# A change to a kernel

A Trainium2 kernel in raw Bass. Each change is traced through the code before it is run; then its result is given, and at the end why.

## The inputs

From the reference program:

~~~python
D_MODEL = 1024
BATCH = 1
SEQ = 256
DEPTH = 2
ATTN_HEADS = 8
ATTN_HEAD_DIM = 64
ATTN_V_DIM = 2 * ATTN_HEAD_DIM
ATTN_WIDTH = ATTN_HEADS * ATTN_V_DIM
Q_BLOCK = 128
NUM_BUCKETS = 32
MAX_DISTANCE = 128
SSM_INNER = 2 * D_MODEL
SSM_HEAD_DIM = 64
SSM_HEADS = SSM_INNER // SSM_HEAD_DIM
SSM_GROUPS = 4
SSM_STATE = 128
SSM_CONV = 5
SSM_CHUNK = 128
SSM_CONV_CH = SSM_INNER + 2 * SSM_GROUPS * SSM_STATE
MOE_GROUPS = 4
MOE_EXPERTS_PER_GROUP = 8
MOE_EXPERTS = MOE_GROUPS * MOE_EXPERTS_PER_GROUP
MOE_TOPK = 2
MOE_FF = 512
MOE_BLOCK = 128
Q_COLS = ATTN_HEADS * 2 * ATTN_HEAD_DIM
K_COLS = ATTN_HEADS * 2 * ATTN_HEAD_DIM
V_COLS = ATTN_WIDTH
Z_COLS = SSM_INNER
XBC_COLS = SSM_CONV_CH
DT_COLS = 2 * SSM_HEADS
GATE_COLS = D_MODEL
SPLITS = list(np.cumsum([Q_COLS, K_COLS, V_COLS, Z_COLS, XBC_COLS, DT_COLS, GATE_COLS]))
IN_COLS = Q_COLS + K_COLS + V_COLS + Z_COLS + XBC_COLS + DT_COLS + 2 * GATE_COLS
RMS_EPS = 1e-6
_drawn_inputs = setup_inputs
def setup_inputs(seed: int = 0) -> dict:
    key = jax.random.key(seed)
    ks = jax.random.split(key, 26)
    f32 = jnp.float32
    L = DEPTH
    def nrm(k, shape, scale):
        return jax.random.normal(k, shape, f32) * scale
    dt0 = jnp.exp(jax.random.uniform(ks[9], (L, 2, SSM_HEADS), f32, math.log(1e-3), math.log(1e-1)))
    return {
        "x": nrm(ks[0], (BATCH, SEQ, D_MODEL), 1.0),
        "norm1_g": 1.0 + nrm(ks[1], (L, D_MODEL), 0.02),
        "w_in": nrm(ks[2], (L, D_MODEL, IN_COLS), D_MODEL ** -0.5),
        "qk_norm_g": 1.0 + nrm(ks[3], (L, 2, ATTN_HEAD_DIM), 0.02),
        "lambda_qk": nrm(ks[4], (L, 4, ATTN_HEAD_DIM), 0.1),
        "attn_head_norm_g": 1.0 + nrm(ks[5], (L, ATTN_V_DIM), 0.02),
        "rel_bias": nrm(ks[6], (NUM_BUCKETS, ATTN_HEADS), 0.5),
        "conv_w": nrm(ks[7], (L, SSM_CONV, SSM_CONV_CH), SSM_CONV ** -0.5),
        "conv_b": nrm(ks[8], (L, SSM_CONV_CH), 0.02),
        "dt_bias": dt0 + jnp.log(-jnp.expm1(-dt0)),
        "a_log": jnp.log(jax.random.uniform(ks[10], (L, 2, SSM_HEADS), f32, 1.0, 16.0)),
        "d_skip": 1.0 + nrm(ks[11], (L, SSM_HEADS), 0.1),
        "ssm_norm_g": 1.0 + nrm(ks[12], (L, SSM_INNER), 0.02),
        "w_attn_out": nrm(ks[13], (L, ATTN_WIDTH, D_MODEL), ATTN_WIDTH ** -0.5),
        "w_ssm_out": nrm(ks[14], (L, SSM_INNER, D_MODEL), SSM_INNER ** -0.5),
        "w_out": nrm(ks[15], (L, D_MODEL, D_MODEL), D_MODEL ** -0.5),
        "norm2_g": 1.0 + nrm(ks[16], (L, D_MODEL), 0.02),
        "w_router_group": nrm(ks[17], (L, D_MODEL, MOE_GROUPS), D_MODEL ** -0.5),
        "b_router_group": nrm(ks[18], (L, MOE_GROUPS), 0.01),
        "w_router_expert": nrm(ks[19], (L, D_MODEL, MOE_EXPERTS), D_MODEL ** -0.5),
        "b_router_expert": nrm(ks[20], (L, MOE_EXPERTS), 0.01),
        "w_exp_gate": nrm(ks[21], (L, MOE_EXPERTS, D_MODEL, MOE_FF), D_MODEL ** -0.5),
        "w_exp_up": nrm(ks[22], (L, MOE_EXPERTS, D_MODEL, MOE_FF), D_MODEL ** -0.5),
        "w_exp_down": nrm(ks[23], (L, MOE_EXPERTS, MOE_FF, D_MODEL), MOE_FF ** -0.5),
    }
def setup_inputs(seed=0):
    import zlib
    import numpy as np
    out = dict(_drawn_inputs(seed))
    spreads = {}
    factors = {'b_router_group': 3.927}
    for name, (base, spread) in spreads.items():
        noise = np.random.default_rng([zlib.crc32(name.encode()), seed]).standard_normal(out[name].shape)
        drawn = base * np.exp(spread * noise) if base else spread * noise
        out[name] = jnp.asarray(drawn.astype(out[name].dtype))
    for name, factor in factors.items():
        out[name] = (out[name] * factor).astype(out[name].dtype)
    return out
~~~

## The kernel

This version passes the check below. Parts that the changes do not touch are left out, as marked.

~~~python
from contextlib import ExitStack
import numpy as np
import concourse.bass as bass
from concourse import mybir
F32 = mybir.dt.float32
F32R = mybir.dt.float32r
BF16 = mybir.dt.bfloat16
I32 = mybir.dt.int32
ALU = mybir.AluOpType
ACT = mybir.ActivationFunctionType
AX = mybir.AxisListType.X
P = 128
D = 1024
DEPTH = 2
TT = 2
KD = D // P
COLS = 512
HEADS, HD = 8, 64
SSM_HEADS, SSM_GROUPS, STATE = 32, 4, 128
GH = SSM_HEADS // SSM_GROUPS
INNER = 2 * D
CONV = 5
EXPERTS, GROUPS, PER_GROUP, FF = 32, 4, 8, 512
CAP = 64
PAIRS = PER_GROUP // 2
ALL_PAIRS = EXPERTS // 2
HALF = 4 * 64
QUARTERS = 4
HALVES = EXPERTS // 4
PASSES = TT * P // CAP
BUCKETS = 32
LOGITS = GROUPS + EXPERTS
# ... lines 33 to 35 left out
EPS = 1e-6
BIG = 1e30
SHARED = 5 * SSM_HEADS + GROUPS + EXPERTS + 4 * HD
# ... lines 39 to 45 stand in the diff
FB = XB + 6
CHUNKS = 8
HIGHS = 4
SLOT = KD * COLS
XBC0 = 3 * D + INNER
DT0 = XBC0 + INNER + 2 * SSM_GROUPS * STATE
GA0 = DT0 + 2 * SSM_HEADS
GM0 = GA0 + D
XT = INNER // P
BC = 2 * SSM_GROUPS
CT = XT + BC
ATT = HEADS * TT
UNITS_SCAN = TT * SSM_GROUPS
FEED = (("v1", FB, -1, 5), ("ga", FB + 1, 5, 10), ("gm", FB + 2, 10, ATT))
REST = (FB + 3) * CHUNKS
# ... lines 61 to 71 left out
def bucket_onehot():
    width = 2 * TT * P
    oh = np.zeros((BUCKETS, width), np.float32)
    for j in range(width - 1):
        oh[int(bucket(np.array(TT * P - 1 - j))), j] = 1.0
    return oh
# ... lines 78 to 85 stand in the diff
def mixer_fills():
    f = [(("hT", k), 4 + k % 4) for k in range(KD)]
    for b in range(PB):
# ... lines 89 to 99 left out
    for c in range(CT + 3):
        if c < CT:
            f.append((("x", c), c % 4))
        if 0 <= c - 3 < XT + SSM_GROUPS:
            f.append((("xT", c - 3), 4 + c % 4))
    for i in range(ATT + 2):
        j, q = i // 2, i % 2
        if i >= 2:
# ... lines 108 to 115 stand in the diff
            f.append((("y", j - 1), 3))
        if 0 <= i - 1 < ATT:
            f.append((("aT", i - 1), 1))
        for name, _, k in feed(i):
            if k == CHUNKS - 1:
                f += [((name, 0, t), 2 * t) for t in range(TT)]
        if q == 0 and i < ATT:
            f.append((("st", j), 3))
    f += [(("ga", 1, t), 2 * t) for t in range(TT)]
    f += [(("gm", 1, t), 1 + 2 * t) for t in range(TT)]
# ... lines 126 to 136 left out
    f += [(("xg", 0, i), b) for i, b in enumerate((7, 2, 5, 6))]
# ... lines 138 to 187 left out
    for key, bank in fills:
# ... lines 189 to 210 left out
    def up(self, ph):
        ph.made[self] = ph.made.get(self, 0) + 1
        return self.sem, self.step
    def made(self, ph):
        return self.at(ph, ph.made[self])
def encoder(nc, x, columns, shared, w_router, w_dt, w_mix, rel_bias, w_exp_gate, w_exp_up, w_exp_down, out):
# ... lines 217 to 220 left out
    with ExitStack() as ctx:
# ... lines 222 to 228 left out
        WORDS = 6 * SLOT + 4 * D + 2 * D + 3 * 2 * D + 4 * D + HEADS * 384 + 4 * D + 1024 + UNITS_SCAN * P + 8 * TT * EXPERTS + 8 * P + (KD + 5 * TT) * 2 * SSM_HEADS
# ... lines 230 to 233 left out
        def region(words):
            at = top[0]
            top[0] += words
            return at
        def view(at, *shape, dt=F32):
            n = int(np.prod(shape))
            views[0] += 1
            v = nc.alloc_sbuf_tensor_at(f"view{views[0]}", [P, n], dt, offset=at_bytes + 4 * at)[:, :]
            if len(shape) == 2:
                return v.rearrange("p (a b) -> p a b", b=shape[1])
            if len(shape) == 3:
                return v.rearrange("p (a b c) -> p a b c", b=shape[1], c=shape[2])
            if len(shape) == 4:
                return v.rearrange("p (a b c d) -> p a b c d", b=shape[1], c=shape[2], d=shape[3])
            return v
        slot_at = [region(SLOT) for _ in range(6)]
        r_h, r_g, r_bt, r_m = region(2 * D), region(2 * D), region(HEADS * 384), region(1024)
# ... lines 251 to 258 stand in the diff
        hTl = view(slot_at[3], KD, TT * P, dt=F32R)
        high = view(slot_at[3] + 2048, HIGHS, COLS, dt=F32R)
        Z = view(slot_at[4], TT, INNER)
        BCT = view(slot_at[5], BC, TT * P)
        Btok = view(slot_at[5] + 2048, TT, SSM_GROUPS * STATE)
        qkn = view(slot_at[5] + 3072, TT, COLS)
        ybuf = view(slot_at[5] + 3072, 2, COLS)
        hTh = view(r_h, KD, TT * P, dt=F32R)
        XN = view(r_xn, TT, D)
        YA = view(r_xn, TT, D)
        qT = view(r_q, HEADS, TT * P)
        kT = view(r_k, HEADS, TT * P)
        V = view(r_v, TT, D)
        yaTh, yaTl = (view(r, HEADS, TT * P, dt=F32R) for r in (r_q, r_k))
        S = view(r_q, TT, PER_GROUP * CAP, dt=F32R)
# ... lines 274 to 288 stand in the diff
        sq = view(r_w, 2 * D)
        acc = view(r_w, 3, TT * P)
        us = view(r_w + 768, 3, TT * P)
        lg = view(r_w, 2, 2, TT * P)
        at_ = view(r_w + 1024, 2, TT * P)
        atT = view(r_w + 1536, 2, TT * P)
# ... lines 295 to 304 stand in the diff
        dtwh, dtwl = (view(r, KD, 2 * SSM_HEADS, dt=F32R) for r in r_lm)
        r_dtw, r_dtm = region(KD * 2 * SSM_HEADS), region(5 * TT * 2 * SSM_HEADS)
        dtw = view(r_dtw, KD, 2 * SSM_HEADS)
        dtm = view(r_dtm, 5, TT, 2 * SSM_HEADS)
        Gm = view(r_dtw, TT * P, dt=F32R)
        S2 = [view(r, TT, HALF, dt=F32R) for r in (r_dtm, r_rt)]
        assert top[0] == WORDS
        stb = sb("stb", [P, COLS])
# ... lines 313 to 315 left out
        wr = sb("wr", [P, KD, GROUPS + EXPERTS])
# ... lines 317 to 324 left out
        dec = sb("dec", [P, EXPERTS])
        maskh = sb("maskh", [P, TT, EXPERTS], BF16)
# ... lines 327 to 337 left out
        o_lq = o_rb + GROUPS + EXPERTS
        bc_dt, bc_al, bc_d, bc_rb = (bc[:, a:b] for a, b in ((0, o_al), (o_al, o_d), (o_d, o_rb), (o_rb, o_lq)))
        bc_lq = bc[:, o_lq:].rearrange("p (a b) -> p a b", b=HD)
# ... lines 341 to 348 stand in the diff
        tmp = [Mt[:, i * 128:(i + 1) * 128].rearrange("p (a b) -> p a b", b=64) for i in range(8)]
        rt = view(r_rt, 8 * TT * EXPERTS).rearrange("p (a t e) -> p a t e", t=TT, e=EXPERTS)
        Xd = view(r_rt, COLS)
# ... lines 352 to 356 left out
        rk = sb("rk", [P, TT, EXPERTS])
        gw = sb("gw", [P, TT, EXPERTS])
        sb_logit = sb("logit", [P, TT, LOGITS + PADS])
        l40 = sb("in_group", [P, TT, EXPERTS + PADS])
        top8 = sb("top8", [P, 2, TT, 8])
        needles = sb("needles", [P, 2, TT, 8])
        found_g = view(r_rt, TT, GROUPS + PADS)
        found_e = view(r_rt + 64, TT, EXPERTS + PADS)
# ... lines 365 to 369 left out
        ring_loads = [len(range(s, BLOCKS, RING)) if s < RING else 0 for s in range(SLOTS)]
        loaded = [sig(f"loaded{s}", ring_loads[s] + sum(parts_of(n) for n in range(ORDER.index(s), 6 * ALL_PAIRS, SLOTS)), 0,
# ... lines 372 to 377 left out
        over_drained = list(zip(*(in_layers(f"over_drained{b}", 0, UNIT_FILLS[b], credit=1) for b in range(8))))
# ... lines 379 to 383 left out
        high_ready = sig("high_ready", BLOCKS * CHUNKS, 0)
        low_ready = sig("low_ready", BLOCKS * CHUNKS, 0)
        chunk_used = sig("chunk_used", CHUNKS_COUNTED, 0)
        tile_high = sig("tile_high", 2 * KD + HEADS + XT, 0)
# ... lines 388 to 443 left out
        def fill(ph, *key):
            bank, n = ph.plan(key)
            sem_ = fills(ph)[bank].up(ph)
            assert ph.made[fills(ph)[bank]] == n, key
            return sem_
        def full(ph, *key):
            bank, n = ph.plan(key)
            return fills(ph)[bank].at(ph, n)
# ... lines 452 to 454 left out
        def free(ph, *key):
            bank, n = ph.plan(key)
            return drains(ph)[bank].at(ph, n - 1)
        def drain(ph, *key):
            bank, _ = ph.plan(key)
            return drains(ph)[bank].up(ph)
        def out_of(ph, *key):
            bank, n = ph.plan(key)
            return drains(ph)[bank].at(ph, n)
# ... lines 464 to 477 stand in the diff
        def all_passed(eng, of, ph):
            for b in range(8):
                eng.wait_ge(*of[b].at(ph, of[b].mixer if ph.unit is None else of[b].unit))
            eng.sem_inc(s_anchor, 1)
        def bank(ph, *key):
            return PS[:, ph.plan(key)[0], :]
# ... lines 484 to 488 left out
        def highs(chunk):
            h = (high2 if chunk >= REST + HIGHS else high)[:, chunk % HIGHS, :]
# ... lines 491 to 502 left out
        def _(sp):
# ... lines 504 to 509 left out
            def vectors(l, ph):
                def lr(a):
                    return a[ds(l, 1)]
                for dst, src in (
                    (bc[:, :], lr(shared).to_broadcast([P, SHARED])),
                    (wr[:, :, :].rearrange("p k c -> p (k c)"), lr(w_router).rearrange("a p c -> p (a c)")),
                ):
                    sp.dma_start(dst, src).then_inc(*small_in.up(ph))
# ... lines 518 to 522 left out
            def layer(l, last):
                ph = Phase(l)
                def lr(a):
                    return a[ds(l, 1)]
                blocks = [w_mix[ds(l * BLOCKS + b, 1)].rearrange("a p f -> p (a f)") for b in range(BLOCKS)]
# ... lines 528 to 538 stand in the diff
                def load_part(n, part, parts, signal=None):
                    slot, width = ORDER[n % SLOTS], SLOT // parts
                    cols = slice(part * width, (part + 1) * width)
                    src = (w_exp_gate, w_exp_up, w_exp_down)[n % 6 // 2][ds(l * EXPERTS + 2 * (n // 6) + n % 2, 1)]
                    to = (slot4 if n % 6 // 2 == 2 else slot8)[slot]
                    sp.dma_start(to.rearrange("p k f -> p (k f)")[:, cols], src.rearrange("a p f -> p (a f)")[:, cols]
                                 ).then_inc(*(signal or loaded[slot]).up(ph))
                def used(n):
                    j, kind = n // 6, n % 6 // 2
                    return full(ph, *(("g", j), ("u", j), ("y2", j, 1))[kind])
                for i, src in enumerate(blocks):
# ... lines 550 to 556 left out
                    sp.dma_start(slot8[i % RING].rearrange("p k c -> p (k c)"), src).then_inc(*loaded[i % RING].up(ph))
# ... lines 558 to 568 left out
                    if i == FB + 5:
                        sp.wait_ge(*out_of(ph, "sc", ATT - 1))
                        sp.wait_ge(*full(ph, "y", UNITS_SCAN - 1))
                        load(0, 0, 0)
                    if i == FB + 7:
                        sp.wait_ge(*full(ph, "gm", 1, 1))
# ... lines 575 to 600 left out
                for n in range(SLOTS + 4, 6 * ALL_PAIRS - 6):
                    sp.wait_ge(*used(n - SLOTS))
# ... lines 603 to 610 left out
                for kind in (0, 1, 2):
                    first = 6 * (ALL_PAIRS - 1) + 2 * kind
                    for n in (first, first + 1):
                        sp.wait_ge(*used(n - SLOTS))
# ... lines 615 to 626 left out
            def gate(ph, j, s):
                sp.dma_start(slot8[4 + s].rearrange("p k f -> p (k f)"), w_exp_gate[expert(ph, j, s)].rearrange("a p f -> p (a f)")
                             ).then_inc(*over_loaded[ph.layer][4 + s].up(ph))
            def up(ph, j, s):
                sp.dma_start(slot8[s].rearrange("p k f -> p (k f)"), w_exp_up[expert(ph, j, s)].rearrange("a p f -> p (a f)")
                             ).then_inc(*over_loaded[ph.layer][s].up(ph))
            def down(ph, j, s):
                sp.dma_start(slot4[2 + s].rearrange("p k f -> p (k f)"), w_exp_down[expert(ph, j, s)].rearrange("a p f -> p (a f)")
# ... lines 635 to 646 left out
                for j in range(PAIRS):
                    pair(ph, j)
            channel_vectors(0, Phase(0))
# ... lines 650 to 657 stand in the diff
            sp.wait_ge(s_out, 16 * 2 * TT)
        @block.tensor
        def _(pe):
# ... lines 661 to 669 left out
            def keep_busy(count):
                for _ in range(count):
                    pe.matmul(PS[:, 3, :], identb[:, :], maskb[:, 0:1, :].to_broadcast([P, 4, P]),
                              start=True, stop=True, skip_group_check=True)
            def bridge(count):
                for _ in range(count):
                    pe.matmul(PS[:, 3, :], ident[:, :], ones[:, :].unsqueeze(1).to_broadcast([P, 4, P]),
                              start=True, stop=True, skip_group_check=True)
            def transpose2(ph, src, key):
                pe.wait_ge(*free(ph, *key))
                for t in range(TT):
                    ins = pe.transpose(bank(ph, *key)[:, t * P:(t + 1) * P], src(t), ident[:, :])
                ins.then_inc(*fill(ph, *key))
            def part_product(ph, keys, chunk, k, last, xh, xl):
                if k == 0:
                    for key in keys:
                        pe.wait_ge(*free(ph, *key))
                pe.wait_ge(*low_ready.at(ph, chunk + 1))
                for t, key in enumerate(keys):
# ... lines 689 to 693 left out
                    if k == last:
                        ins.then_inc(*fill(ph, *key))
# ... lines 696 to 705 left out
            def layer(l):
# ... lines 707 to 718 left out
                def qk_transpose(b):
                    for t in range(TT):
                        pe.wait_ge(*out_of(ph, "p", b, t))
                        pe.wait_ge(*free(ph, "qkT", b, t))
# ... lines 723 to 725 left out
                        ins.then_inc(*fill(ph, "qkT", b, t))
                for b in range(PB):
# ... lines 728 to 732 left out
                    if b == 2:
                        pe.wait_ge(*dtwl_ready.at(ph, 1))
                        pe.wait_ge(*free(ph, "dtT"))
# ... lines 736 to 740 left out
                        ins.then_inc(*fill(ph, "dtT"))
                        qk_transpose(1)
                    if b == 3:
                        pe.wait_ge(*out_of(ph, "dtT"))
                        pe.wait_ge(*free(ph, "dt"))
# ... lines 746 to 748 left out
                        ins.then_inc(*fill(ph, "dt"))
                    if b == 5:
                        pe.wait_ge(*a_ready.at(ph, 1))
                        pe.wait_ge(*free(ph, "ac"))
# ... lines 753 to 758 left out
                        ins.then_inc(*fill(ph, "ac"))
                    if b == 7:
                        pe.wait_ge(*parts_ready.at(ph, 1))
                        pe.wait_ge(*free(ph, "cum"))
# ... lines 763 to 768 left out
                        ins.then_inc(*fill(ph, "cum"))
                for c in range(CT + 3):
                    if c < CT:
                        pe.wait_ge(*free(ph, "x", c))
                        o = bank(ph, "x", c)[:, 0:TT * P]
                        for half in range(2):
# ... lines 775 to 782 left out
                            ins.then_inc(*(fill(ph, "x", c) if half else chunk_used.up(ph)))
                    e = c - 3
                    if 0 <= e < XT + SSM_GROUPS:
                        src = us[:, e % 3, :] if e < XT else BCT[:, e - XT, :]
                        pe.wait_ge(*u_ready.at(ph, e + 1))
                        pe.wait_ge(*free(ph, "xT", e))
# ... lines 789 to 791 left out
                        ins.then_inc(*fill(ph, "xT", e))
# ... lines 793 to 796 left out
                def decay_sums(i):
                    j, q = i // 2, i % 2
                    c, g = j // SSM_GROUPS, j % SSM_GROUPS
                    pe.wait_ge(*free(ph, "D", j, q))
# ... lines 801 to 812 left out
                    ins.then_inc(*fill(ph, "D", j, q))
                def scores(i):
                    h, qt = i // 2, i % 2
                    pe.wait_ge(*free(ph, "sc", i))
# ... lines 817 to 822 left out
                    ins.then_inc(*fill(ph, "sc", i))
# ... lines 824 to 826 left out
                def next_gate(k):
                    part_product(ph, [("ga", 1, t) for t in range(TT)], REST + k, k, CHUNKS - 1, hTh, hTl)
# ... lines 829 to 832 left out
                for e in range(XT, XT + SSM_GROUPS):
                    pe.wait_ge(*out_of(ph, "xT", e))
                for i in range(ATT + 2):
                    j, q = i // 2, i % 2
                    c, g = j // SSM_GROUPS, j % SSM_GROUPS
                    cs = slice(c * P, (c + 1) * P)
                    if i >= 2:
# ... lines 840 to 842 left out
                        pe.wait_ge(*free(ph, "o", e))
                        for t in range(TT):
                            ins = pe.matmul(bank(ph, "o", e)[:, 0:P], atT[:, e % 2, t * P:(t + 1) * P],
                                            V[:, t, h * P:(h + 1) * P], start=(t == 0), stop=(t == TT - 1))
                        ins.then_inc(*fill(ph, "o", e))
                    if i < ATT:
# ... lines 849 to 861 stand in the diff
                        pe.matmul(bank(ph, "off", j), BCT[:, SSM_GROUPS + g, cs], stb[:, :],
                                  start=True, stop=True).then_inc(*fill(ph, "off", j))
                    if q == 0 and 1 <= j <= UNITS_SCAN:
                        e = j - 1
                        pe.wait_ge(*M_ready.at(ph, 2 * j))
                        pe.wait_ge(*free(ph, "y", e))
                        for h in range(GH):
                            hc = ((e % SSM_GROUPS) * GH + h) * 64
                            ins = pe.matmul(bank(ph, "y", e)[:, h * 64:(h + 1) * 64], M[:, h, :],
                                            Xtok[:, e // SSM_GROUPS, hc:hc + 64], start=True, stop=True)
                        ins.then_inc(*fill(ph, "y", e))
                    if i == ATT:
                        next_gate(0)
                    if 0 <= i - 1 < ATT:
                        e = i - 1
                        pe.wait_ge(*at_ready.at(ph, e + 1))
                        pe.wait_ge(*free(ph, "aT", e))
# ... lines 879 to 881 left out
                        ins.then_inc(*fill(ph, "aT", e))
# ... lines 883 to 885 left out
                    if q == 0 and i < ATT:
                        pe.wait_ge(*xd_ready.at(ph, j + 1))
                        pe.wait_ge(*free(ph, "st", j))
                        pe.matmul(bank(ph, "st", j), Btok[:, 1 - c, g * P:(g + 1) * P], Xd[:, :],
                                  start=True, stop=True).then_inc(*fill(ph, "st", j))
# ... lines 891 to 894 left out
                pe.wait_ge(*z_done.at(ph, UNITS_SCAN))
# ... lines 896 to 925 left out
                def logits(k):
                    if k == 0:
                        pe.wait_ge(*free(ph, "lg"))
# ... lines 929 to 940 left out
                product(ph, both("wo", 1), FB + 12, 1, mgTh, mgTl, behind=first_rows)
                for k in range(KD // 2, KD):
                    row_transposes(k)
# ... lines 944 to 950 stand in the diff
                pe.matmul(PS[:, 1, 0:32], tris[:, :], msk[:, 0, :], start=True, stop=True)
                pe.matmul(PS[:, 1, 32:64], tris[:, :], msk[:, 1, :], start=True, stop=False)
                pe.matmul(PS[:, 1, 32:64], onesb[:, :], msk[:, 0, :], start=False, stop=True)
                pe.matmul(PS[:, 1, 64:96], onesb[:, :], msk[:, 0, :], start=True, stop=False)
                pe.matmul(PS[:, 1, 64:96], onesb[:, :], msk[:, 1, :], start=False, stop=True
                          ).then_inc(*fill(ph, "rank"))
                keep_busy(5)
# ... lines 958 to 967 left out
            def scatter(ph, j, t):
                for n in range(2):
                    pe.wait_ge(*out_of(ph, "y2", j, n))
                    pe.wait_ge(*out_of(ph, "G", j))
                    pe.wait_ge(*free(ph, "s", j, t, n))
                    o, pick_t = bank(ph, "s", j, t, n), Gm[:, t * P:(t + 1) * P]
                    pe.matmul(o, pick_t, yeh[:, n, :], start=True, stop=False)
                    pe.matmul(o, pick_t, yel[:, n, :], start=False, stop=True
                              ).then_inc(*fill(ph, "s", j, t, n))
            def put_back(ph, j, n):
# ... lines 978 to 981 left out
                for t in range(TT):
                    pe.wait_ge(*free(ph, "s", j, t, n))
                    o, pick_t = bank(ph, "s", j, t, n), Gm[:, t * P:(t + 1) * P]
                    pe.matmul(o, pick_t, high_rows, start=True, stop=False)
                    pe.matmul(o, pick_t, low_rows, start=False, stop=True).then_inc(*fill(ph, "s", j, t, n))
            def first_pass(ph):
                def gather(h, i):
# ... lines 989 to 991 left out
                    pe.wait_ge(*free(ph, *key))
# ... lines 993 to 998 left out
                    ins.then_inc(*fill(ph, *key))
# ... lines 1000 to 1008 left out
                for i in range(4):
                    pe.wait_ge(*free(ph, "xg", 0, i))
# ... lines 1011 to 1016 left out
                for i in range(4):
                    first_gather(i, 1, XNl).then_inc(*fill(ph, "xg", 0, i))
                def turned_selection(j):
# ... lines 1020 to 1022 left out
                    pe.wait_ge(*free(ph, "G", j))
# ... lines 1024 to 1029 left out
                    ins.then_inc(*fill(ph, "G", j))
                for j in range(ALL_PAIRS):
                    h, at = j // 2, (j % 2) * 2 * CAP
                    for kind, name in enumerate(("g", "u")):
                        if j < ALL_PAIRS - 1:
                            pe.wait_ge(*here(ph, j, kind, 0))
                            pe.wait_ge(*here(ph, j, kind, 1))
                        pe.wait_ge(*free(ph, name, j))
                        for k in range(KD):
                            if kind == 0 and j % 2 == 0 and k % 2 == 0:
                                pe.wait_ge(*out_of(ph, "xg", h, k // 2))
                            if j == ALL_PAIRS - 1 and k % 2 == 0:
                                pe.wait_ge(*tail_loaded[kind][k // 2].at(ph, 2))
# ... lines 1043 to 1049 stand in the diff
                        ins.then_inc(*fill(ph, name, j))
                        if kind == 0:
                            if j:
# ... lines 1053 to 1060 left out
                    pe.wait_ge(*free(ph, "hh", j))
                    for k in range(FF // P):
                        ins = pe.transpose(PS[:, 2, k * P:(k + 1) * P], hh[:, k * P:(k + 1) * P], ident[:, :])
                    ins.then_inc(*fill(ph, "hh", j))
                    if j:
                        turned_selection(j)
                    if gathered(j):
                        gather(h + 1, 1)
                    pe.wait_ge(*out_of(ph, "hh", j))
# ... lines 1070 to 1076 stand in the diff
                    if j < ALL_PAIRS - 1:
                        for e in range(2):
                            pe.wait_ge(*here(ph, j, 2, e))
                        for n in range(2):
                            pe.wait_ge(*free(ph, "y2", j, n))
# ... lines 1082 to 1085 left out
                    else:
                        for n in range(2):
                            pe.wait_ge(*free(ph, "y2", j, n))
# ... lines 1089 to 1099 left out
            def unit(ph):
                pe.wait_ge(*over_S[ph.layer].at(ph, 1))
                for k in range(KD):
                    pe.wait_ge(*free(ph, "xg", k))
# ... lines 1104 to 1107 left out
                    ins.then_inc(*fill(ph, "xg", k))
# ... lines 1109 to 1111 left out
                for j in range(PAIRS):
                    for name, first in (("g", 4), ("u", 0)):
                        pe.wait_ge(*over_loaded[ph.layer][first].at(ph, j + 1))
                        pe.wait_ge(*over_loaded[ph.layer][first + 1].at(ph, j + 1))
                        pe.wait_ge(*free(ph, name, j))
# ... lines 1117 to 1121 left out
                        ins.then_inc(*fill(ph, name, j))
# ... lines 1123 to 1125 left out
                    pe.wait_ge(*free(ph, "hh", j))
                    for k in range(FF // P):
                        ins = pe.transpose(PS[:, 2, k * P:(k + 1) * P], hh[:, k * P:(k + 1) * P], ident[:, :])
                    ins.then_inc(*fill(ph, "hh", j))
                    if j:
                        scatter(ph, j - 1, 1)
                    pe.wait_ge(*free(ph, "G", j))
# ... lines 1133 to 1137 left out
                    ins.then_inc(*fill(ph, "G", j))
# ... lines 1139 to 1141 left out
                    for n in range(2):
                        pe.wait_ge(*free(ph, "y2", j, n))
# ... lines 1144 to 1149 left out
                        ins.then_inc(*fill(ph, "y2", j, n))
# ... lines 1151 to 1156 left out
        def _(act):
# ... lines 1158 to 1161 left out
            def cast(ph, first, count):
                for chunk in range(first, first + count):
                    b, c = divmod(chunk, CHUNKS)
                    if c == 0:
                        act.wait_ge(*loaded[b % RING].at(ph, b // RING + 1))
                    if chunk == REST + HIGHS:
                        act.wait_ge(*M_ready.at(ph, 2 * UNITS_SCAN))
                        act.wait_ge(*full(ph, "st", UNITS_SCAN - 1))
                    if chunk >= HIGHS:
                        act.wait_ge(*chunk_free(ph, chunk))
                    nc.scalar.activation(highs(chunk), weights(slot8, chunk), ACT.Copy).then_inc(*high_ready.up(ph))
# ... lines 1173 to 1176 left out
            def layer(l):
# ... lines 1178 to 1205 left out
                for b in range(PB):
                    nxt = (b + 1) * CHUNKS
                    cast(ph, nxt, 2)
                    if b == 1:
                        act.wait_ge(*dtw_in.at(ph, 1))
                        nc.scalar.activation(dtwh.rearrange("p k h -> p (k h)"), dtw.rearrange("p k h -> p (k h)"),
                                             ACT.Copy).then_inc(*dtwh_ready.up(ph))
# ... lines 1213 to 1254 left out
                    if b == 7:
                        act.wait_ge(*full(ph, "cum"))
                        nc.scalar.activation(cumT.rearrange("p c d l -> p (c d l)"), PS[0:3 * SSM_HEADS, 6, :],
                                             ACT.Copy).then_inc(*drain(ph, "cum"))
                for c in range(CT + 3):
# ... lines 1260 to 1274 left out
                    if 0 <= e < XT + SSM_GROUPS:
                        dst = Xtok[:, :, e * P:(e + 1) * P] if e < XT else Btok[:, :, (e - XT) * P:(e - XT + 1) * P]
                        act.wait_ge(*full(ph, "xT", e))
                        nc.scalar.activation(dst, bank(ph, "xT", e)[:, 0:TT * P].rearrange("p (t c) -> p t c", t=TT),
                                             ACT.Copy).then_inc(*drain(ph, "xT", e))
                for i in range(ATT + 2):
                    j, q = i // 2, i % 2
                    c, g = j // SSM_GROUPS, j % SSM_GROUPS
                    if i >= 2:
                        e = i - 2
                        act.wait_ge(*full(ph, "o", e))
                        nc.scalar.activation(YA[:, e % 2, (e // 2) * P:(e // 2 + 1) * P], bank(ph, "o", e)[:, 0:P],
                                             ACT.Copy, scale=small[:, 24 + 2 * (e % 2):25 + 2 * (e % 2)]
                                             ).then_inc(*drain(ph, "o", e))
                    if i < ATT:
                        if i >= 2:
                            act.wait_ge(*M_ready.at(ph, i - 1))
                        act.wait_ge(*full(ph, "D", j, q))
                        if i == 0:
                            act.wait_ge(*bias_ready.at(ph, 1))
                        for d, to in enumerate((Lms[i % 2], PS[:, 5, :])):
                            for n in range(4):
                                hc = d * SSM_HEADS + g * GH + q * 4 + n
                                ns = slice(n * P, (n + 1) * P)
# ... lines 1299 to 1308 stand in the diff
                        if e >= 2:
                            act.wait_ge(*full(ph, "o", e - 2))
                        nc.scalar.activation(atT[:, e % 2, :], bank(ph, "aT", e)[:, 0:TT * P], ACT.Copy
# ... lines 1312 to 1319 left out
                    for name, b, k in (() if i else tuple(feed(-1))) + tuple(feed(i)):
                        cast(ph, b * CHUNKS + k + HIGHS, 1)
                        if k == CHUNKS - 1:
                            for t in range(TT):
                                dst = {"v1": V[:, t, COLS:], "ga": ga0[:, t, :], "gm": gm0[:, t, :]}[name]
                                act.wait_ge(*full(ph, name, 0, t))
                                nc.scalar.activation(dst, bank(ph, name, 0, t), ACT.Copy
                                                     ).then_inc(*drain(ph, name, 0, t))
                    if i < ATT and q == 0:
# ... lines 1329 to 1331 left out
                        nc.scalar.activation(stb[:, :], bank(ph, "st", j), ACT.Copy).then_inc(*drain(ph, "st", j))
                cast(ph, REST + 4, 2)
# ... lines 1334 to 1336 left out
                cast(ph, REST + 6, 6)
                def sigmoid(name, to):
                    for t in range(TT):
                        act.wait_ge(*full(ph, name, 1, t))
                        nc.scalar.activation(to[:, t, :], bank(ph, name, 1, t), ACT.Sigmoid
                                             ).then_inc(*drain(ph, name, 1, t))
                sigmoid("ga", sga[1])
                for c in range(CHUNKS):
                    cast(ph, REST + 12 + c, 1)
# ... lines 1346 to 1363 stand in the diff
                    high_of(ph, yaTh[:, h, :], ("yT", h), small[:, 12:13])
                cast(ph, REST + 44, 22)
                for k in range(KD // 2):
                    high_of(ph, mgTh[:, k, :], ("gT", k))
                cast(ph, REST + 66, 6)
                for k in range(KD // 2, KD):
                    high_of(ph, mgTh[:, k, :], ("gT", k))
                cast(ph, REST + 72, 8)
                for n in range(2):
                    for t in range(TT):
                        act.wait_ge(*out_of(ph, "wo", n, t))
                        nc.scalar.activation(sq[:, (2 * n + t) * COLS:(2 * n + t + 1) * COLS],
                                             X[:, t, n * COLS:(n + 1) * COLS], ACT.Square,
# ... lines 1377 to 1381 left out
                for t in range(TT):
                    ins = nc.scalar.activation(XNh[:, t, :], X[:, t, :], ACT.Copy, scale=st[:, 64 + t:65 + t])
# ... lines 1384 to 1397 left out
                check_made(ph, {"high_ready": high_ready, "tile_high": tile_high, "sumsq": sumsq, "u_ready": u_ready,
                                "softa": softa, "p_ready": p_ready, "rexp": rexp, "L_ready": L_ready})
# ... lines 1400 to 1425 left out
            def gate(ph, j):
                act.wait_ge(*full(ph, "g", j))
                act.wait_ge(*free(ph, "u", j))
# ... lines 1429 to 1434 left out
            def selection_out(ph, j):
# ... lines 1436 to 1438 left out
                act.wait_ge(*free(ph, "y2", j, 1))
# ... lines 1440 to 1454 left out
            def rest(ph, j):
# ... lines 1456 to 1460 left out
                act.wait_ge(*free(ph, "y2", j, 1))
                nc.scalar.activation(Gm, PS[:, 7, 0:TT * P], ACT.Copy)
                nc.scalar.activation(gcol[:, :], PS[:, 7, TT * P:TT * P + 1], ACT.Copy).then_inc(*drain(ph, "G", j))
# ... lines 1464 to 1478 left out
        def _(dve):
# ... lines 1480 to 1504 left out
            def layer(l):
# ... lines 1506 to 1509 left out
                def rsqrt(n, count, width, done=None):
                    var, half, y, a, r = (st[:, o:o + n] for o in (0, 16, 32, 48, 64))
                    v.tensor_scalar(var, var, 1.0 / width, EPS, ALU.mult, ALU.add).then_inc(*rs_in.up(ph))
# ... lines 1513 to 1532 left out
                def rsqrt_by_column(count, width):
# ... lines 1534 to 1541 left out
                    for step in range(3):
                        to = r if step == 2 else y
# ... lines 1544 to 1650 left out
                for i in range(ATT + 2):
# ... lines 1652 to 1687 left out
                    if i < ATT:
                        Lm = Lms[i % 2]
                        dve.wait_ge(*L_ready.at(ph, i + 1))
                        v.tensor_tensor(Lm, PS[:, 5, :], Lm, ALU.add).then_inc(*drain(ph, "D", j, q))
# ... lines 1692 to 1700 left out
                        if q == 0:
                            if g == 0:
                                dve.wait_ge(*out_of(ph, "cb", c))
                            if j:
                                dve.wait_ge(*full(ph, "y", j - 1))
                        dve.wait_ge(*out_of(ph, "D", j, q))
# ... lines 1707 to 1721 left out
                def scan_gated(n):
                    for t in range(TT):
                        dve.wait_ge(*full(ph, "ws", n, t))
                        if n:
                            dve.wait_ge(*out_of(ph, "gm", 1, t))
# ... lines 1727 to 1735 left out
                for n in range(2):
                    for t in range(TT):
# ... lines 1738 to 1740 left out
                        if n:
                            dve.wait_ge(*out_of(ph, "ga", 1, t))
# ... lines 1743 to 1747 left out
                        v.tensor_tensor(m_, m_, sgm[n][:, t, :], ALU.add).then_inc(*mg_ready.up(ph))
# ... lines 1749 to 1933 left out
        def _(pool):
# ... lines 1935 to 2037 left out
def laid_out(inputs):
# ... lines 2039 to 2052 left out
    main, ga, gm = (blocked(w) for w in (w_in[:, :, :DT0], w_in[:, :, GA0:GM0], w_in[:, :, GM0:]))
# ... lines 2054 to 2062 left out
def kernel(**inputs):
# ... lines 2064 to 2070 left out
    for name in _INS:
        a = _np.ascontiguousarray(inputs[name])
        arrays[f"in_{name}_dram"] = a
        args.append(nc.dram_tensor(f"in_{name}_dram", a.shape, _mybir.dt.from_np(a.dtype), kind="ExternalInput").ap())
    for i, (shape, dtype) in enumerate(_OUTS):
        dt = _mybir.dt.from_np(_np.dtype(dtype))
        args.append(nc.dram_tensor(f"out_{i}_dram", shape, dt, kind="ExternalOutput").ap())
# ... lines 2078 to 2080 left out
~~~

## The check

Each version is built for the chip and then run in the instruction-level simulator with its race detector on. The run must end, and the outputs must be finite and agree with the reference within bounds. A version can fail by a data race, a semaphore race, a deadlock, NaN or inf, wrong values, a read of memory that it has not written, or a refusal by the build. The simulator fills memory that was never written with NaN and refuses most reads of bytes that still belong to an earlier tile.

## Change 1, to the kernel above

~~~diff
--- before.py
+++ after.py
@@ -39,7 +39,6 @@
 SLOTS = 10
 RING = 3
 ORDER = (7, 3, 6, 4, 5, 8, 1, 2, 0, 9)
-PIECES = ((0, 2048), (2048, 1024), (3072, 1024))
 BLOCKS = 28
 PB = 9
 XB = PB
@@ -78,8 +77,6 @@
 def parts_of(n):
     if n >= 6 * ALL_PAIRS - 6:
         return 0
-    if n % SLOTS == SLOTS - 1:
-        return len(PIECES)
     return {SLOTS: 4, SLOTS + 1: 4, SLOTS + 2: 2, SLOTS + 3: 2}.get(n, 1)
 def gathered(j):
     return j % 2 == 1 and j // 2 + 1 < HALVES
@@ -108,8 +105,8 @@
             f.append((("o", i - 2), 1))
         if i < ATT:
             f += [(("D", j, q), 4), (("sc", i), 6)]
-            if i < TT:
-                f.append((("cb", i), 1))
+            if i == 0:
+                f += [(("cb", 0), 1), (("cb", 1), 3)]
         if q and i < ATT:
             f.append((("off", j), 3))
         if q == 0 and 1 <= j <= UNITS_SCAN:
@@ -251,8 +248,8 @@
         slot_at += [r_h, r_bt]
         X = view(region(2 * D), TT, D)
         r_xn = region(2 * D)
-        r_q, r_k, r_v = region(2 * D), region(2 * D), region(2 * D)
-        slot_at.append(r_q)
+        r_q, r_k, r_v, r_cbt, r_x = region(2 * D), region(2 * D), region(2 * D), region(UNITS_SCAN * P), region(4 * D)
+        slot_at += [r_q, r_v + D]
         slot8 = [view(a, KD, COLS) for a in slot_at]
         slot4 = [view(a, FF // P, D) for a in slot_at]
         low8 = [view(a, KD, COLS, dt=F32R) for a in slot_at[:RING]]
@@ -274,15 +271,14 @@
         XNl = view(r_xn, TT, D, dt=F32R)
         Sg = view(r_q + 1024, TT, PER_GROUP * CAP)
         yeh, yel = (view(r_v + i * 2 * COLS, 2, COLS, dt=F32R) for i in range(2))
-        r_x = region(4 * D)
         Xtok = view(r_x, TT, INNER)
         ymTh, ymTl = (view(r, XT, TT * P, dt=F32R) for r in (r_x, slot_at[5]))
         mgTh, mgTl = (view(r_x + i * 2 * D, KD, TT * P, dt=F32R) for i in range(2))
         rowT = view(r_xn, KD, TT * P)
         xgT = view(r_x, KD, PER_GROUP * CAP)
-        xgT1 = view(r_x, KD, HALF)
+        xgT1 = view(r_x + 2 * D, KD, HALF)
         yh, yl = (view(r_v + i * COLS, COLS, dt=F32R) for i in range(2))
-        yh_end, yl_end = (view(r_x + i * COLS, COLS, dt=F32R) for i in range(2))
+        yh_end, yl_end = (view(r_x + 2 * D + i * COLS, COLS, dt=F32R) for i in range(2))
         BT = view(r_bt, HEADS, 384)
         r_w = region(2 * D)
         XNh = view(r_w, TT, D, dt=F32R)
@@ -295,10 +291,9 @@
         ga0, gm0 = (view(r_g + i * 1024, TT, COLS) for i in range(2))
         sga, sgm = ([view(r + n * 1024, TT, COLS) for n in range(2)] for r in (r_v, r_w))
         junk = view(r_q, 2 * D)
-        r_cbt, r_rt = region(UNITS_SCAN * P), region(8 * TT * EXPERTS)
+        r_rt = region(8 * TT * EXPERTS)
         cbt = view(r_cbt, UNITS_SCAN, P)
         high2 = view(r_cbt, HIGHS, COLS, dt=F32R)
-        pieces = (r_x + 2 * D, r_v + D, r_cbt)
         M = view(r_m, GH, P)
         r_lm = [region(4 * P) for _ in range(2)]
         Lms = [view(r, 4 * P) for r in r_lm]
@@ -341,8 +336,6 @@
         st = sb("stat", [P, 96])
         small = sb("small", [P, 48])
         dtv, av, nac, eac, dend = (dtm[:, i] for i in range(5))
-        piece8 = [view(at, n // COLS, COLS) for at, (_, n) in zip(pieces, PIECES)]
-        piece4 = [view(at, n // D, D) for at, (_, n) in zip(pieces, PIECES)]
         ebias = av
         Mt = M[:, :, :].rearrange("p a b -> p (a b)")
         parts = Mt[:, 256:448].bitcast(BF16).rearrange("p (c d s h) -> p c d s h", c=TT, d=2, s=3)
@@ -464,14 +457,6 @@
         def expert_block(j, kind, e):
             n = 6 * j + 2 * kind + e
             return n, ORDER[n % SLOTS]
-        def rows8(slot, k):
-            if slot < len(slot8):
-                return slot8[slot][:, k, :]
-            return piece8[0][:, k, :] if k < 4 else piece8[k // 2 - 1][:, k % 2, :]
-        def rows4(slot, k):
-            if slot < len(slot4):
-                return slot4[slot][:, k, :]
-            return piece4[0][:, k, :] if k < 2 else piece4[k - 1][:, 0, :]
         def here(ph, j, kind, e):
             n, slot = expert_block(j, kind, e)
             return loaded[slot].at(ph, ring_loads[slot] + sum(parts_of(m) for m in range(n % SLOTS, n + 1, SLOTS)))
@@ -528,11 +513,6 @@
                 def load(j, kind, e):
                     n, slot = expert_block(j, kind, e)
                     src = (w_exp_gate, w_exp_up, w_exp_down)[kind][ds(l * EXPERTS + 2 * j + e, 1)]
-                    if slot == SLOTS - 1:
-                        for to, (at, width) in zip(piece4 if kind == 2 else piece8, PIECES):
-                            sp.dma_start(to.rearrange("p k f -> p (k f)"), src.rearrange("a p f -> p (a f)")[:, at:at + width]
-                                         ).then_inc(*loaded[slot].up(ph))
-                        return
                     to = (slot4 if kind == 2 else slot8)[slot]
                     sp.dma_start(to.rearrange("p k f -> p (k f)"), src.rearrange("a p f -> p (a f)")
                                  ).then_inc(*loaded[slot].up(ph))
@@ -650,8 +630,8 @@
             for l in range(DEPTH):
                 layer(l, l == DEPTH - 1)
             rows = out.rearrange("b (t p) d -> p (b t) d", p=P)
-            for t in range(TT):
-                for n in range(2):
+            for n in range(2):
+                for t in range(TT):
                     cols = slice(n * COLS, (n + 1) * COLS)
                     sp.wait_ge(*out_of(Phase(DEPTH - 1), "s", ALL_PAIRS - 1, t, n))
                     sp.dma_start(rows[:, t, cols], X[:, t, cols]).then_inc(s_out, 16)
@@ -849,13 +829,13 @@
                         if i:
                             decay_sums(i)
                             scores(i)
-                        if i < TT:
-                            pe.wait_ge(*free(ph, "cb", i))
+                        for c_ in range(TT if i == 0 else 0):
+                            pe.wait_ge(*free(ph, "cb", c_))
                             for n in range(SSM_GROUPS):
-                                ins = pe.matmul(bank(ph, "cb", i)[:, n * P:(n + 1) * P],
-                                                BCT[:, n, i * P:(i + 1) * P], BCT[:, SSM_GROUPS + n, i * P:(i + 1) * P],
+                                ins = pe.matmul(bank(ph, "cb", c_)[:, n * P:(n + 1) * P],
+                                                BCT[:, n, c_ * P:(c_ + 1) * P], BCT[:, SSM_GROUPS + n, c_ * P:(c_ + 1) * P],
                                                 start=True, stop=True)
-                            ins.then_inc(*fill(ph, "cb", i))
+                            ins.then_inc(*fill(ph, "cb", c_))
                     if q and i < ATT:
                         pe.wait_ge(*out_of(ph, "st", j))
                         pe.wait_ge(*free(ph, "off", j))
@@ -944,7 +924,7 @@
                 for k in range(KD // 2, KD):
                     ins = logits(k)
                 ins.then_inc(*fill(ph, "lg"))
-                keep_busy(20)
+                keep_busy(15)
                 pe.wait_ge(*mask_ready.at(ph, 1))
                 pe.wait_ge(*free(ph, "rank"))
                 msk = maskh
@@ -1043,7 +1023,7 @@
                             for e in range(2):
                                 ins = pe.matmul(bank(ph, name, j)[e * CAP:(e + 1) * CAP, :],
                                                 xgT1[:, k, at + e * CAP:at + (e + 1) * CAP],
-                                                rows8(expert_block(j, kind, e)[1], k),
+                                                slot8[expert_block(j, kind, e)[1]][:, k, :],
                                                 start=(k == 0), stop=(k == KD - 1))
                             if j == 0 and k in ((1, 3, 5) if kind == 0 else (3,)):
                                 ins.then_inc(*quarter_used.up(ph))
@@ -1070,7 +1050,7 @@
                     def down(n, k):
                         for e in range(2):
                             ins = pe.matmul(PS[e * CAP:(e + 1) * CAP, 3 + n, :], hhT[:, k, e * CAP:(e + 1) * CAP],
-                                            rows4(expert_block(j, 2, e)[1], k)[:, n * COLS:(n + 1) * COLS],
+                                            slot4[expert_block(j, 2, e)[1]][:, k, n * COLS:(n + 1) * COLS],
                                             start=(k == 0), stop=(k == FF // P - 1))
                         if k == FF // P - 1:
                             ins.then_inc(*fill(ph, "y2", j, n))
@@ -1299,10 +1279,10 @@
                                 ins = nc.scalar.activation(to[:, ns], PS[:, 4 + d, ns], ACT.Exp,
                                                            bias=ebias[:, c, hc:hc + 1])
                         ins.then_inc(*L_ready.up(ph))
-                        if i < TT:
-                            act.wait_ge(*full(ph, "cb", i))
-                            nc.scalar.activation(cbt[:, i * SSM_GROUPS:(i + 1) * SSM_GROUPS, :].rearrange("p g l -> p (g l)"),
-                                                 bank(ph, "cb", i), ACT.Copy).then_inc(*drain(ph, "cb", i))
+                        for c_ in range(TT if i == 0 else 0):
+                            act.wait_ge(*full(ph, "cb", c_))
+                            nc.scalar.activation(cbt[:, c_ * SSM_GROUPS:(c_ + 1) * SSM_GROUPS, :].rearrange("p g l -> p (g l)"),
+                                                 bank(ph, "cb", c_), ACT.Copy).then_inc(*drain(ph, "cb", c_))
                     if 0 <= i - 1 < ATT:
                         e = i - 1
                         act.wait_ge(*full(ph, "aT", e))
@@ -1346,18 +1326,20 @@
                     for k in (2 * c, 2 * c + 1):
                         high_of(ph, ymTh[:, k, :], ("mT", k), vcol[:, GS + k:GS + k + 1])
                 sigmoid("gm", sgm[1])
-                for name, raw, to in (("ga", ga0, sga[0]), ("gm", gm0, sgm[0])):
+                cast(ph, REST + 20, 1)
+                for n, (name, raw, to) in enumerate((("ga", ga0, sga[0]), ("gm", gm0, sgm[0]))):
                     act.wait_ge(*out_of(ph, name, 0, 1))
                     nc.scalar.activation(to.rearrange("p t c -> p (t c)"), raw.rearrange("p t c -> p (t c)"),
                                          ACT.Sigmoid).then_inc(*gate_ready.up(ph))
+                    cast(ph, REST + 21 + n, 1)
                 act.wait_ge(*rs_in.at(ph, 6))
                 act.wait_ge(*z_done.at(ph, 8))
                 for t in range(TT):
-                    cast(ph, REST + 20 + 3 * t, 3)
                     if t:
                         act.wait_ge(*sumsq.made(ph))
                     nc.scalar.activation(junk, Z[:, t, :], ACT.Square, accum_out=small[:, t:t + 1]
                                          ).then_inc(*sumsq.up(ph))
+                    cast(ph, REST + 23 + 2 * t, 2 - t)
                 cast(ph, REST + 26, 10)
                 for h in range(HEADS):
                     cast(ph, REST + 36 + h, 1)
~~~

### Trace

1. Hunks in order.
 - Constants: `PIECES` goes.
 - `parts_of`: its slot 9 case goes, so one part per load.
 - `mixer_fills`: `cb 1` moves from trip 1, bank 1 to trip 0, bank 3.
 - Regions: `r_cbt` and `r_x` are placed right after `r_v`, and slot 9 becomes `r_v + D`.
 - `xgT1` and `yh_end`/`yl_end` move to `r_x + 2 * D`.
 - `piece8`, `piece4`, `rows8`, `rows4` and the three-DMA load go.
 - Output DMAs: the loops over n and t swap.
 - PE: both `cb` products are issued at i = 0.
 - `keep_busy(20)` becomes 15.
 - Expert matmuls read `slot8`/`slot4`.
 - ACT: both `cb` drains are at i = 0.
 - ACT: casts REST+20 to REST+25 are spread differently.

2. Space and contiguity. In words, `r_v` is 2048, `r_cbt` is `UNITS_SCAN * P` = 8·128 = 1024, and `r_x` is 4096. Slot 9 starts at r_v+1024 and takes SLOT = 8·512 = 4096: 1024 of r_v, 1024 of r_cbt and 2048 of r_x. It ends exactly at r_x+2048. The regions are only reordered, so `assert top[0] == WORDS` still sees the same sum. `slot_at` has 6 + 2 + 2 = 10 entries, so index 9 exists in both `slot8` and `slot4` (4·1024 = 4096).

3. Does anything live in slot 9 while weights are there? `xgT1` is 8·256 = 2048 words, now r_x+2048 to r_x+4096, outside the slot. `yh_end`/`yl_end` take r_x+2048 to r_x+3072, aliasing `xgT1` exactly as they did at r_x, and outside slot 9. `yh`/`yl` take r_v to r_v+1024, just below it. In the first pass the two halves of r_x simply trade places. `yel` does fill r_v+1024 on, but it did so against the old piece too, and its printed use in `scatter` belongs to the overflow units. The full `xgT` and `ymTh` cover both halves equally.

4. First load of slot 9, n = 9 (j = 1, kind 1, e = 1). Its r_x part now overwrites `mgTh`, where it used to overwrite `mgTl`. Is the release still right? The old load also wrote `r_cbt`, which is `high2`, the right-hand factor of the last `wo` chunks. `part_product` takes `xh` and `xl` for each chunk and signals on its last matmul, and PE matmuls complete in program order. A wait covering the last `high2` chunk therefore covers both mgT halves. The wait itself is in lines 575 to 600, which are left out. `xgT1` now overlies `mgTl`; it is written from the `xg` banks, whose gathers follow the `wo` product on PE, so filling `xg` implies those reads have ended.

5. Counts for slot 9. Its loads are n = 9, 19, ..., 89, nine of them, each now one DMA and one increment step. `loaded` sums `parts_of` = 1 for each, and `here` sums the same: n = 9 waits for 1, n = 49 for 5, n = 89 for 9. `parts_of` and `load` agree. `load_part` in its split form covers n = 10 to 13, slots 7, 3, 6, 4. The tail n = 90 to 95 uses slots 7, 3, 6, 4, 5, 8. Neither touches slot 9. Reuse waits on `used(n - SLOTS)`: n = 19 waits for the `u` fill of pair 1, after the last read of n = 9.

6. `cb` plan order. PE `fill` asserts that the made count equals the planned one. In the plan at i = 0 bank 1 gets cb0 and bank 3 gets cb1, then `st 0` on bank 3; feed banks are 0 and 2. PE issues cb0, cb1 and later `st 0`. At i = 1 bank 3 gets `off 0`, and bank 1 gets `aT 0`, as PE does. At i = 2, `y 0` then `st 1` on bank 3 both come after `off 0`. The order matches.

7. Bank 3 ownership. The last x tile, c = 23, is in bank 23 % 4 = 3, and `free(ph, "cb", 1)` waits for the preceding fill's drain there. `st 0` then waits for cb1's drain, which ACT posts with `drain(ph, "cb", c_)`. ACT's copy of bank 3 thus ends before PE's planned write there. `bridge` and `keep_busy` write `PS[:, 3, :]` with no wait of their own; could one run while ACT reads cb1? No call to them stands on the printed lines between cb1 and `st 0`; lines 883 to 885 are left out and nothing is concluded from them.

8. Deadlock at i = 0? ACT does D, `L_ready`, cb0, cb1, then feed casts and `st 0`. Neither `cb` fill needs an ACT action later than its own drain. DVE waits `out_of(ph, "cb", c)` at j = 0 for c = 0, and at j = 4 (i = 8) for c = 1. The second count on bank 3 is long passed, and the wait is greater-or-equal. At i = 1 `aT 0` on bank 1 needs cb0's drain, already posted.

9. cb1 operands. `BCT[:, n, 128:256]` and the C half are read one trip earlier. PE waits before the loop on `out_of(ph, "xT", e)` for e = 16 to 19, whose transposes take both token tiles. Readiness of the C channels for cb0 is set in left-out lines; `off 0` at i = 1 comes after both. The destination, cbt units 4 to 7, is r_cbt; the only other printed mixer writer there, `high2`, starts at REST+4 after `M_ready` reaches 16.

10. Cast sequence. Old: 20–22, 23–25, then 26. New: 20, then 21 and 22 in the gate loop; t = 0 casts (23, 2) = 23, 24; t = 1 casts (25, 1); then 26. Each chunk is cast once, in order, so `high_ready` counts hold and `chunk_free` still guards each high slot. Is a cycle possible? Cast REST+20 waits until PE has used REST+16, before the first `gate_ready`. That chunk needs its low part and the mT tiles, whose high parts ACT has finished above. `gate_ready` supplies the merge gates `sga`/`sgm`; the printed gate merge, `scan_gated`, follows `full(ph, "ws", n, t)`, later than REST+16. Chunks 20–22 already preceded the first `sumsq`. Block FB+5, holding 16 to 23, is already loaded; cast 24 opens FB+6 after the gates, as it did. No cycle shows.

11. Remaining places. The output loop keeps one `out_of` wait per (t, n) and the n-then-t order agrees with `put_back`; four DMAs still meet `16 * 2 * TT`. Five fewer `keep_busy` matmuls remove no wait, since `mask_ready` and `free(ph, "rank")` follow. Expert operands keep float32 views with unit inner step.

12. Weighing. No printed line gives a fault. The riskiest new access is cb1 in bank 3, closed by `free(ph, "cb", 1)` before it and `st 0`'s free wait after it. Next is slot 9 over `mgTh`, whose load wait is unseen but already had to cover `high2`. The forecast is that the kernel passes, with residual risk in the left-out waits.

Verdict before the run: it passes the check (chance of passing: 87 in 100).

### Result

The version failed with a data race.

~~~text
RaceCondition: Single-core race (core 0)
WRITE(view46_94) without proper synchronization with prior op READ(view73_121) which is Pool instruction #211, but this WRITE is only synchronized with Pool instructions through #209.
Prior Instruction I-22956 :  PL TensorTensor wait:S[high_ready]>=155 out=[dt.float32r@view23_71_set+1024:[[4096, 128], [1, 512]]] in=[dt.float32@view3_51_set+1024:[[4096, 128], [1, 512]], dt.float32r@view73_121_set+1024:[[2048, 128], [1, 512]]] op=AluOpType.subtract  update:S[low_ready]++1
Current Instruction I-15002 : ACT Activation wait:S[filled4]>=28 out=[dt.float32r@view46_94_set:[[4096, 128], [1, 256]]] in=[dt.float32@PS_set+2048:[[4096, 128], [1, 256]], 0, dt.float32@vcol0_set+16:[[179, 128], [1, 1]], 0] func=ActivationFunctionType.Copy  update:S[tile_high]++1
~~~

## Trying a fix

ACT writes `ymTh[:, 0, :]` at `r_x`: vcol column 16, 256 words from bank 4. Pool I-22956 waits `high_ready` 155, so it subtracts chunk 154 = REST + 10 and reads `high2` at +1024, slot 154 % 4 = 2. `high2` takes HIGHS * COLS = 2048 words, but `r_cbt` has 1024. Before the change the rest ran into `r_rt` and `r_lm[0]`, 512 words each. The hunk placing `r_x` right after `r_cbt` puts slots 2 and 3 on the first 1024 words of `r_x`, under `Xtok`, `ymTh` and `mgTh`. ACT is ordered behind Pool #209, not #211. A wait would not stop the casts overwriting live operands. A repair must supply a home for those slots: `r_rt` + `r_lm[0]` is where the passing version had them. No other printed view newly crosses a region's end.

~~~diff
--- before.py
+++ after.py
@@ -294,5 +294,5 @@
         r_rt = region(8 * TT * EXPERTS)
         cbt = view(r_cbt, UNITS_SCAN, P)
-        high2 = view(r_cbt, HIGHS, COLS, dt=F32R)
+        high2 = [view(a + i * COLS, COLS, dt=F32R) for a in (r_cbt, r_rt) for i in range(2)]
         M = view(r_m, GH, P)
         r_lm = [region(4 * P) for _ in range(2)]
@@ -473,5 +473,5 @@
             return of[b % RING][:, c, :]
         def highs(chunk):
-            h = (high2 if chunk >= REST + HIGHS else high)[:, chunk % HIGHS, :]
+            h = high2[chunk % HIGHS] if chunk >= REST + HIGHS else high[:, chunk % HIGHS, :]
             return h.rearrange("p (k c) -> p k c", k=4) if XB <= chunk // CHUNKS < FB else h
         def chunk_free(ph, chunk):
~~~

Slots 0 and 1 stay in `r_cbt`; slots 2 and 3 return to `r_rt` and `r_lm[0]`, whose neighbours and waits are those of the passing version. Each slot is still 128 by 512 in float32r, and no region changes size. Slot 9 stays contiguous. A left-out use of `high2` as one view would break. Otherwise the risk is what the race hid: slot 9's load over `mgTh`, the early `cb` product and the moved casts. A pass is likely. Chance of passing: 85 in 100.

The patched version passed the check.

The run confirms that returning slots 2 and 3 of `high2` to `r_rt` and `r_lm[0]` removes the race; the patched version was not run on a chip. The patch cures the fault, adds no wait and gives up no part of the change. Two statements are false. "No other printed view newly crosses a region's end": slot 9 does, deliberately, from `r_v` through `r_cbt`. "whose neighbours" are unchanged: `r_cbt` no longer precedes `r_rt`.

## Why change 1 failed

The rule is the code's region arithmetic: `view` takes a start and a shape and never checks where the region ends, so a view that overruns uses whatever is placed next. In the passing kernel the last earlier uses of those words, `Xd` and `Lms[0]`, are covered by the `M_ready` and `st` waits at `chunk == REST + HIGHS`. What orders the later users of `r_rt`, such as `rt` and `S2[1]`, behind the last reads of `high2` stands in left-out lines; the passing runs are the evidence for it. A chip would be exposed too: the Trainium skill's overview calls engines independent processors and unsynchronised access to one memory a real hazard.

The trace in hindsight. Step 2 stopped too early, at a true line: "The regions are only reordered, so `assert top[0] == WORDS` still sees the same sum." The sum says nothing about a view that runs past its own region. Step 4 called `r_cbt` simply "`high2`", and step 9 treated `high2` as a writer inside `r_cbt`. Neither multiplied its shape.

Step 3 asked only what lives in slot 9. The same question for `high2` would have placed its rows 2 and 3 on `ymTh`. Step 10 followed the casts by count and credited `chunk_free` with guarding each high slot; it never asked which other buffer shares those bytes. On the printed lines `chunk_free`, whose body is left out, is waited on only before a cast; the message shows that the write to `ymTh` was not ordered behind Pool's read. The `M_ready` and `st` waits before chunk REST+HIGHS hinted that `high2` overlays other buffers.

Step 12's "No printed line gives a fault" was therefore false: the `region` calls and the lines of `high2`, `ymTh` and `Xtok` are all printed and show the overlap. The step ranked cb1 in bank 3 as the main risk. The patched version passed with cb1 and slot 9 as the change left them, so the check found fault with neither.

To carry over. When a change reorders allocated regions, compare each view's full size with the region it starts in; a view that overruns depends on its neighbours, and an unchanged total does not show that.
